# A change to a kernel

A Trainium2 kernel in raw Bass. Each change is traced through the code before it is run; then its result is given, and at the end why.

## The inputs

From the reference program:

~~~python
D_MODEL = 1024
BATCH = 1
SEQ = 256
DEPTH = 1
GRID_W = 64
CTX_LEN = 256
N_DA_HEADS = 4
DA_HEAD_DIM = 64
DA_V_DIM = 2 * DA_HEAD_DIM
QK_WIDTH = N_DA_HEADS * 2 * DA_HEAD_DIM
ATTN_WIDTH = N_DA_HEADS * DA_V_DIM
N_FOURIER_GROUPS = 4
FOURIER_GROUP_DIM = 128
FOURIER_WIDTH = N_FOURIER_GROUPS * FOURIER_GROUP_DIM
MIX_WIDTH = ATTN_WIDTH + FOURIER_WIDTH
IN_PROJ_WIDTH = 2 * QK_WIDTH + ATTN_WIDTH + FOURIER_WIDTH
ROPE_THETA = 10000.0
ROPE_AXIS_DIM = DA_HEAD_DIM // 2
Q_BLOCK = 128
N_GROUPS = 4
EXPERTS_PER_GROUP = 8
N_EXPERTS = N_GROUPS * EXPERTS_PER_GROUP
TOP_K = 2
D_EXPERT = 512
MOE_BLOCK = 128
N_MOD = 6
EPS = 1e-6
DEPTH_2 = 2
N_MIXERS = 4
D_FF = 2816
REL_BUCKETS = 32
REL_MAX_DIST = 2048
REL_HEADS = 8
A_HEADS = 8
A_HEAD_DIM = D_MODEL // A_HEADS
IDX_HEADS = 8
IDX_DIM = 64
TOPK_MAX = 256
A_SPLITS = (D_MODEL, 2 * D_MODEL, 3 * D_MODEL,
            3 * D_MODEL + IDX_HEADS * IDX_DIM,
            3 * D_MODEL + IDX_HEADS * IDX_DIM + IDX_DIM)
def setup_inputs(seed=0):
    out = dict(first_inputs(seed))
    for name, value in second_inputs(seed + 1).items():
        if name != "x":
            out[name + "_2"] = value
    return out
def setup_inputs(seed=0):
    import zlib
    import numpy as np
    out = dict(_drawn_inputs(seed))
    spreads = {}
    factors = {'g_mix_norm': 2.755,
     'lambda_q1': 3.524,
     'lambda_k1': 5.768,
     'g_subln': 3.322,
     'b_router_group': 5.204,
     'b_router_expert': 5.559,
     'b_b_in_2': 3.993,
     'b_ln_g_2': 3.439,
     'b_ln_b_2': 8.0,
     'g_ffn_norm': 3.057,
     'b_b_sp_2': 3.297}
    for name, (base, spread) in spreads.items():
        noise = np.random.default_rng([zlib.crc32(name.encode()), seed]).standard_normal(out[name].shape)
        drawn = base * np.exp(spread * noise) if base else spread * noise
        out[name] = __import__('jax').numpy.asarray(drawn.astype(out[name].dtype))
    for name, factor in factors.items():
        out[name] = (out[name] * factor).astype(out[name].dtype)
    return out
~~~

## The kernel

This version passes the check below. Parts that the changes do not touch are left out, as marked.

~~~python
import math
from contextlib import ExitStack
import numpy as np
import concourse.bass as bass
from concourse import mybir
ALU = mybir.AluOpType
ACT = mybir.ActivationFunctionType
F32 = mybir.dt.float32
F32R = mybir.dt.float32r
AX_X = mybir.AxisListType.X
P = 128
D = 1024
KT = D // P
T = 256
# ... lines 15 to 17 left out
UW = 256
RING = 4
SPLIT = 3
# ... lines 21 to 49 left out
U_ADA1 = 0
U_IN = U_ADA1 + 8
U_ADA2 = U_IN + 8
# ... lines 53 to 71 left out
def split_of(u):
    if U_IN <= u < U_ADA2:
        return u - U_IN
    return u - U_OUT + 8 if u >= U_OUT else None
def unit_of(v):
    return v + U_IN if v < 8 else v - 8 + U_OUT
# ... lines 78 to 128 left out
def build(nc, x, c, ctx, c_ctx, w_ada, b_ada, g_mix_norm, g_ffn_norm, w_in, lambda_q1, lambda_k1,
# ... lines 130 to 134 left out
    with stack:
# ... lines 136 to 139 left out
        ring = sb("ring", [P, RING, KT * UW])
        xT = sb("xT", [P, KT, T])
        scr_at = nc.sbuf_base
        scr = sb("scr", [P, KT * T])
        hT = scr[:, :].rearrange("p (k t) -> p k t", k=KT)
        split_at = nc.sbuf_base
        w_hi, w_lo = sb("w_hi", [P, SPLIT, KT * UW], F32R), sb("w_lo", [P, SPLIT, KT * UW], F32R)
        h_at = nc.sbuf_base
        h_both = sb("h_both", [P, KT, 2, T], F32R)
        h_hi, h_lo = h_both[:, :, 0, :], h_both[:, :, 1, :]
# ... lines 150 to 152 left out
        gated = sb("gated", [P, 6 * 512])
        con = sb("con", [P, NCONST])
        cols = sb("cols", [P, 2 * P])
# ... lines 156 to 162 left out
        accf = acc[:, :, :].rearrange("p k t -> p (k t)")
# ... lines 164 to 171 left out
        dft_ccos, dft_csin = const("dft_ccos"), const("dft_csin")
        causal = const("causal").rearrange("p (t n) -> p t n", t=TT)
        buckets = const("buckets")
        groups = const("groups")
        before, slots = const("before"), const("slots")
        blocks, within = const("blocks"), const("within")
        used = [0]
        def area(n, at=None):
            if at is None:
                at = used[0]
                used[0] += n
            assert at + n <= 18432, (at, n)
            return arena[:, at:at + n]
        rows1 = scr[:, 0:P]
        rows2 = scr[:, P:2 * P]
        rows3 = scr[:, 2 * P:2 * P + 64]
        rows4 = scr[:, 3 * P:4 * P]
        ada_b = cols[:, 0:48]
        g_mix = cols[:, 48:56]
        g_ffn = cols[:, 56:64]
        g_fin = cols[:, 64:72]
        norm2 = cols[:, 72:120]
        g_fin2 = cols[:, 120:128]
        c_cols = cols[:, 128:144]
        bu_cols = cols[:, 144:168]
        lng_cols = cols[:, 168:192]
        lnb_cols = cols[:, 192:216]
        sub_col = cols[:, 216:217]
        lam_cols = cols[:, 217:221]
        NR2 = 16 + 24 + 24 + 24 + 1
# ... lines 202 to 207 left out
        csil = gated[:, 1536:1536 + 32 * KT].rearrange("p (k j) -> p k j", j=32)
# ... lines 209 to 221 left out
        weights_in = [sem(f"weights_in{i}") for i in range(RING)]
        unit_done = sem("unit_done")
        consts_in, rows_in, x_in, ctx_in = sem("consts_in"), sem("rows_in"), sem("x_in"), sem("ctx_in")
# ... lines 225 to 229 left out
        first_hi, first_lo = sem("first_hi"), sem("first_lo")
        vec_ps, cols_ready, csil_ready = sem("vec_ps"), sem("cols_ready"), sem("csil_ready")
        reldist_sb, reldist_out = sem("reldist_sb"), sem("reldist_out")
        rel_ps = sem("rel_ps")
        x_ps, ctx_ps, x_ready, ctx_ready = sem("x_ps"), sem("ctx_ps"), sem("x_ready"), sem("ctx_ready")
# ... lines 235 to 237 left out
        sq_ready, ss_ready, std_ready = sem("sq_ready"), sem("ss_ready"), sem("std_ready")
# ... lines 239 to 244 left out
        w_hi_ready, w_lo_ready, h_hi_ready, h_lo_ready = (sem("w_hi_ready"), sem("w_lo_ready"), sem("h_hi_ready"),
                                                          sem("h_lo_ready"))
# ... lines 247 to 334 left out
        ring_flat = ring[:, :, :].rearrange("p r n -> p (r n)")
# ... lines 336 to 341 left out
        rank = gated[:, 2816:2880].rearrange("p (t e) -> p t e", t=TT)
        r_rank = gated[:, 2816:2880].rearrange("p (t e) -> p e t", t=TT)
        over = gated[:, 2880:2944].rearrange("p (t e) -> p t e", t=TT)
        most = gated[:, 2944:2945]
        fb_sil, fb_prod, fb_hid = (gated[:, 512 * q:512 * q + 512].rearrange("p (m t) -> p m t", m=2)
# ... lines 347 to 381 left out
        affB = gated[:, 0:BT * P].rearrange("p (k t) -> p k t", k=BT)
        sqB = scr
        sil = gated[:, 0:1024].rearrange("p (b m t) -> p b m t", b=2, m=2)
        hid = gated[:, 1024:2048].rearrange("p (b m t) -> p b m t", b=2, m=2)
        spb = scr[:, 0:512].rearrange("p (j t k) -> p j t k", j=2, t=2)
# ... lines 387 to 390 left out
        head_diag = [gated[:, 512 + 512 * j:1024 + 512 * j] for j in range(2)]
        std_heads, r_heads = gated[:, 2560:2568], gated[:, 2568:2576]
        nbias, sums, rsum = (sm(16).rearrange("p (s m) -> p s m", m=2) for _ in range(3))
        reltab = sb("reltab", [32, HEADS2])
        reldist = gated[0:HEADS2, 0:512]
        rstd_ctx, std_ctx = gated[:, 1024:1024 + T], gated[:, 1280:1280 + T]
        mod_rows = gated[:, 2048:2560]
        rows2d = lambda v: v.rearrange("(r q) -> r q", q=P)
        ROWS = [(rows1[0:48, :], rows2d(b_ada[0])), (rows1[48:56, :], rows2d(g_mix_norm[0])),
                (rows1[56:64, :], rows2d(g_ffn_norm[0])), (rows1[64:72, :], rows2d(g_final)),
                (rows1[72:120, :], norm_g_2.rearrange("l n (r q) -> (l n r) q", q=P)),
                (rows1[120:128, :], rows2d(final_g_2)),
                (rows2[0:24, :], rows2d(b_b_in_2[0, 0:BH])), (rows2[24:48, :], rows2d(b_ln_g_2[0])),
                (rows2[48:72, :], rows2d(b_ln_b_2[0])), (rows2[72:73, :], g_subln),
                (rows3[0:1, :], lambda_q1), (rows3[1:2, :], lambda_q2),
                (rows3[2:3, :], lambda_k1), (rows3[3:4, :], lambda_k2), (reltab[:, :], rel_table_2)]
        N_ROWS = len(ROWS)
        C_ROWS = [(rows4[0:8, :], rows2d(c[0])), (rows4[8:16, :], rows2d(c_ctx))]
# ... lines 409 to 431 left out
        def slot_cols(u, w=UW):
            return ring[:, u % RING, 0:KT * w].rearrange("p (k f) -> p k f", k=KT)
        def slot_wide(u):
            return ring[:, u % RING, :].rearrange("p (k f) -> p k f", k=KT // 2)
        def wide_of(view, lo, half):
            return view[:, half * (KT // 2):(half + 1) * (KT // 2), lo:lo + 2 * UW]
        def slot_rows(u):
            return ring[:, u % RING, :].rearrange("p (k f) -> p k f", k=2)
# ... lines 440 to 445 left out
        def halves(hi, v, w=UW, rows=False):
            a = hi[:, v % SPLIT, :]
            return a.rearrange("p (k f) -> p k f", k=2) if rows else a[:, 0:KT * w].rearrange("p (k f) -> p k f", k=KT)
        def landed(eng, u, i=None):
            n = 16 * (u // RING + 1)
            eng.wait_ge(weights_in[u % RING], n if i is None else i * (16 * TURN // RING) + n)
        TAIL = split_of(U_A + 2)
        def split_high(v, i=None):
# ... lines 454 to 462 left out
            nc.scalar.activation(w_hi[:, v % SPLIT, 0:n], ring[:, u % RING, 0:n], ACT.Copy).then_inc(w_hi_ready, 1)
        def split_low(v, i=None, eng=nc.vector):
# ... lines 465 to 468 left out
            eng.tensor_tensor(w_lo[:, v % SPLIT, 0:n], ring[:, u % RING, 0:n],
                              w_hi[:, v % SPLIT, 0:n].bitcast(F32), ALU.subtract).then_inc(w_lo_ready, 1)
# ... lines 471 to 486 left out
        def _(sp):
# ... lines 488 to 498 left out
            def fetch(u, dst, src, i=None):
                vacant(u, i)
                sp.dma_start(dst, src).then_inc(weights_in[u % RING], 16)
# ... lines 502 to 522 left out
            for a in range(8):
                fetch(U_ADA1 + a, ring[:, (U_ADA1 + a) % RING, :], ada_v[0, a])
            for a in range(2):
                fetch(U_IN + a, slot_cols(U_IN + a), in_v[a])
            sp.dma_start(c_rows, ctx[0].rearrange("(t p) d -> p t d", p=P)).then_inc(ctx_in, 16)
            for a in range(2, 8):
                fetch(U_IN + a, slot_cols(U_IN + a), in_v[a])
            for a in range(16):
                fetch(U_ADA2 + a, ring[:, (U_ADA2 + a) % RING, :], ada_v[1 + a // KT, a % KT])
# ... lines 532 to 583 left out
            with sp.If(sp.value_load(flag[0:1, 0:1], min_val=0, max_val=1)):
                sp.wait_ge(spread_done, NP)
                with sp.Fori(0, NE) as i:
                    for half in range(2):
                        sp.wait_ge(fb_down, i * 2 + (half + 1))
                        sp.dma_start(fb_w[:, 0, :].rearrange("p (k f) -> p k f", k=KT), gate_v[half, i]).then_inc(fb_in, 16)
                        sp.dma_start(fb_w[:, 1, :].rearrange("p (k f) -> p k f", k=KT), up_v[half, i]).then_inc(fb_in, 16)
                        sp.dma_start(fb_w[:, 2, :].rearrange("p (k f) -> p k f", k=2), down_v[half, i]).then_inc(fb_in, 16)
            feed(0)
            for a, lo in enumerate(A_UNITS):
                u = U_A + a
                if a == 2:
                    vacant(u)
                    tail = slot_cols(u, 136)
                    sp.dma_start(tail[:, :, 0:64], ain_v[:, :, lo:lo + 64]).then_inc(weights_in[u % RING], 16)
# ... lines 599 to 622 left out
        def _(pe):
# ... lines 624 to 626 left out
            def split(u, i=None):
                v = split_of(u)
                pe.wait_ge(w_lo_ready, v + 1 if i is None else i * TURN + (v + 1))
                return v
            def triple(dst, w, x, first, last):
                mm(dst, w[0], x[0], start=first, stop=False, skip_group_check=True)
                mm(dst, w[0], x[1], start=False, stop=False, skip_group_check=True)
                return mm(dst, w[1], x[0], start=False, stop=last, skip_group_check=True)
            def project3(dst, v, fresh=None, ks=range(KT), opens=True, closes=True, src=(h_hi, h_lo)):
                wh, wl = halves(w_hi, v), halves(w_lo, v)
                for k in ks:
                    if fresh is not None:
                        pe.wait_ge(h_lo_ready, fresh + k + 1)
                    for m in range(2):
                        f = slice(m * P, (m + 1) * P)
                        last = triple(dst[:, m * T:(m + 1) * T], (wh[:, k, f], wl[:, k, f]),
                                      (src[0][:, k, :], src[1][:, k, :]), opens and k == ks[0] and m == 0, closes and k == ks[-1])
                return last
            def high_terms(dst, w, x, first):
                mm(dst, w[0], x[0], start=first, stop=False, skip_group_check=True)
                return mm(dst, w[1], x[0], start=False, stop=False, skip_group_check=True)
            def halves_apart(banks, v):
                wh, wl = halves(w_hi, v), halves(w_lo, v)
                for m in range(2):
                    f = slice(m * P, (m + 1) * P)
                    for k in range(KT):
                        mm(banks[:, m, :], wh[:, k, f], h_both[:, k, :, :], start=k == 0, stop=False,
                           skip_group_check=True)
                        last = mm(banks[:, m, T:2 * T], wl[:, k, f], h_hi[:, k, :], start=False, stop=k == KT - 1,
                                  skip_group_check=True)
                return last
            def first_halves_apart(banks, v, fresh):
                wh, wl = halves(w_hi, v), halves(w_lo, v)
                for k in range(KT):
                    pe.wait_ge(h_hi_ready, fresh + k + 1)
                    for m in range(2):
                        f = slice(m * P, (m + 1) * P)
                        mm(banks[:, m, 0:T], wh[:, k, f], h_hi[:, k, :], start=k == 0, stop=False, skip_group_check=True)
                        mm(banks[:, m, T:2 * T], wl[:, k, f], h_hi[:, k, :], start=False, stop=False,
                           skip_group_check=True)
                for k in range(KT):
                    pe.wait_ge(h_lo_ready, fresh + k + 1)
                    for m in range(2):
                        last = mm(banks[:, m, T:2 * T], wh[:, k, m * P:(m + 1) * P], h_lo[:, k, :], start=False,
                                  stop=k == KT - 1, skip_group_check=True)
                return last
            def first_project3(dst, v, fresh):
                wh, wl = halves(w_hi, v), halves(w_lo, v)
                for k in range(KT):
                    pe.wait_ge(h_hi_ready, fresh + k + 1)
                    for m in range(2):
                        f = slice(m * P, (m + 1) * P)
                        high_terms(dst[:, m * T:(m + 1) * T], (wh[:, k, f], wl[:, k, f]), (h_hi[:, k, :],), k == 0 and m == 0)
                for k in range(KT):
                    pe.wait_ge(h_lo_ready, fresh + k + 1)
                    for m in range(2):
                        last = mm(dst[:, m * T:(m + 1) * T], wh[:, k, m * P:(m + 1) * P], h_lo[:, k, :], start=False,
                                  stop=k == KT - 1, skip_group_check=True)
                return last
            def wide(v):
                return tuple(h[:, v % SPLIT, :].rearrange("p (k f) -> p k f", k=KT // 2) for h in (w_hi, w_lo))
            def wide_rows3(banks, v, half, fresh=None):
                wh, wl = wide(v)
                for t in range(TT):
                    r = slice(t * P, (t + 1) * P)
                    for j in range(KT // 2):
                        k = half * (KT // 2) + j
                        if fresh is not None and t == 0:
                            pe.wait_ge(h_hi_ready, fresh + k + 1)
                        mm(banks[t], h_hi[:, k, r], wh[:, j, :], start=k == 0, stop=False, skip_group_check=True)
                        last = mm(banks[t], h_hi[:, k, r], wl[:, j, :], start=False, stop=False, skip_group_check=True)
                        if fresh is None:
                            last = mm(banks[t], h_lo[:, k, r], wh[:, j, :], start=False, stop=False, skip_group_check=True)
                if fresh is not None:
                    for t in range(TT):
                        r = slice(t * P, (t + 1) * P)
                        for j in range(KT // 2):
                            k = half * (KT // 2) + j
                            if t == 0:
                                pe.wait_ge(h_lo_ready, fresh + k + 1)
                            last = mm(banks[t], h_lo[:, k, r], wh[:, j, :], start=False, stop=False, skip_group_check=True)
                return last
            def project_rows3(dst, v, src=(h_hi, h_lo)):
                wh, wl = halves(w_hi, v), halves(w_lo, v)
                for t in range(TT):
                    r = slice(t * P, (t + 1) * P)
                    for k in range(KT):
                        last = triple(dst[:, t * UW:(t + 1) * UW], (src[0][:, k, r], src[1][:, k, r]),
                                      (wh[:, k, :], wl[:, k, :]), t == 0 and k == 0, k == KT - 1)
# ... lines 716 to 722 left out
            def norm(n, bank, o=None):
                o = wk[:, bank, 0:T] if o is None else o
                sq = scr[:, :].rearrange("p (k t) -> p k t", k=KT)
                for k in range(KT):
                    if k % 2 == 0:
                        pe.wait_ge(sq_ready, 4 * n + k // 2 + 1)
                    last = mm(o, ones, sq[:, k, :], start=(k == 0), stop=(k == KT - 1))
                last.then_inc(ss_ready, 1)
# ... lines 731 to 740 left out
            def ada_rows(u, k, bank):
                arrived(u)
                for gr in range(ADA_GROUPS):
                    last = mm(accf[32 * gr:32 * gr + 32, bank * 512:(bank + 1) * 512], csil[:, k, :],
                              ring[:, u % RING, gr * 512:(gr + 1) * 512], start=(k == 0), stop=(k == KT - 1),
                              skip_group_check=True)
                last.then_inc(unit_done, 1)
            def ada_sum(bank):
                pe.wait_ge(ada_part, KT)
                products = ring[:, (U_ADA2 + KT - 1) % RING, :]
                for q in range(2 * ADA_GROUPS):
                    at = bank * 512 + q % 2 * 256
                    mm(accf[16 * (q - q % 2):16 * (q - q % 2) + 32, at:at + 256], ones[:, 0:32],
                       products[:, q * 256:(q + 1) * 256], start=True, stop=True, skip_group_check=True).then_inc(unit_done, 1)
# ... lines 755 to 758 left out
                    last = mm(accf[:, at:at + 8], mod_rows[:, m * P:(m + 1) * P], sel, start=True, stop=True)
                last.then_inc(modcol_ps, 1)
            wkf = wk[:, :, :].rearrange("p b (c t) -> p (b c) t", t=T)
            pe.wait_ge(consts_in, 16)
            pe.wait_ge(c_in, 32)
            nc.tensor.transpose(accf[:, 0:16], rows4[0:16, :], ident[0:16, 0:16]).then_inc(c_ps, 1)
            pe.wait_ge(x_in, 16)
            for t in range(TT):
                for k in range(KT):
# ... lines 768 to 783 stand in the diff
            g = [0]
            def group(fill, ends_unit=False):
                n = g[0]
                if n >= 2:
                    pe.wait_ge(grp_out, n - 1 if n < FRONT else n - 3)
# ... lines 789 to 798 stand in the diff
            pe.wait_ge(mod_ready, 1)
            for t in range(TT):
                for k in range(KT):
                    last = nc.tensor.transpose(acc[:, k, t * P:(t + 1) * P], c_rows[:, t, k * P:(k + 1) * P], ident)
            last.then_inc(ctx_ps, 1)
            v = split(U_IN + 1)
            group(lambda b: project3(b, v), ends_unit=True)
            norm(1, 0, accf[:, 0:T])
            pe.wait_ge(lamp_ready, 1)
            mm(accf[:, 1024:1026], ones[0:64, :], lam_prod[0:64, :], start=True, stop=True).then_inc(lam_ps, 1)
            for a in range(2, 4):
                v = split(U_IN + a)
                group(lambda b: project3(b, v))
            pe.wait_ge(tables_in, 16)
            mm(accf[0:HEADS2, 512:1024], reltab[:, :], buckets[0:32, :], start=True, stop=True).then_inc(rel_ps, 1)
            def rotate(r):
# ... lines 815 to 817 left out
                elif r == 1:
                    pe.wait_ge(reldist_sb, 1)
                elif r == 2:
# ... lines 821 to 825 left out
            for a in range(2, 4):
                group(lambda b: project3(b, split_of(U_IN + a), src=hc), ends_unit=True)
                rotate(2 * a - 4)
                rotate(2 * a - 3)
            def v_of_tokens(a):
                v = split(U_IN + a)
                group(lambda b: project_rows3(b, v))
            def v_of_context(a):
                v = split_of(U_IN + a)
                group(lambda b: project_rows3(b, v, src=hc), ends_unit=True)
            def fourier_in(a):
                v = split(U_IN + a)
# ... lines 838 to 868 left out
            def ada_third(a):
                ada_rows(U_ADA2 + KT + a, a, 1)
# ... lines 871 to 898 left out
            def head_cols(j):
                pe.wait_ge(exp_ready, 8)
                pe.wait_ge(sub_sq, j + 1)
                for q in range(4):
                    last = mm(wk[:, j, q:q + 1], scr[:, j * 512 + q * P:j * 512 + (q + 1) * P], ones[:, 0:1],
# ... lines 904 to 911 left out
            for s in range(8):
# ... lines 913 to 919 left out
                elif s == 1:
                    v_of_context(5)
                elif s == 2:
                    fourier_in(6)
                elif s == 3:
                    fourier_in(7)
                elif s == 4:
# ... lines 927 to 930 left out
                elif s == 5:
                    ada_third(1)
                    fourier_tokens(1, 2)
                elif s == 6:
# ... lines 935 to 950 left out
            def mixed(a):
                v, dst = split(U_OUT + a), accf[:, a * 512:(a + 1) * 512]
                if a == 0:
                    project3(dst, v, ks=(4, 5, 6, 7, 0, 1), closes=False)
                    pe.wait_ge(mix_lo_ready, 3)
                    project3(dst, v, ks=(2, 3), opens=False).then_inc(unit_done, 1)
                else:
                    project3(dst, v).then_inc(unit_done, 1)
# ... lines 959 to 967 left out
            project3(accf[:, 1536:2048], split(U_OUT + 3)).then_inc(unit_done, 1)
            def router(ks):
                for k in ks:
                    for t in range(TT):
                        last = mm(wk[:, 1, 64 * t:64 * t + 36], xT[:, k, t * P:(t + 1) * P], wra[:, k, :],
                                  start=(k == 0 and t == 0), stop=(k == KT - 1), skip_group_check=True)
# ... lines 974 to 978 left out
            for t in range(TT):
                mm(wk[:, 2, t:t + 1], sq_some[:, t * P:(t + 1) * P], ones[:, 0:1], start=(t == 0), stop=False,
                   skip_group_check=True)
            pe.wait_ge(sq_ready, 12)
            for k in (6, 7):
                for t in range(TT):
                    last = mm(wk[:, 2, t:t + 1], scr[:, k * T + t * P:k * T + (t + 1) * P], ones[:, 0:1], start=False,
                              stop=(k == 7), skip_group_check=True)
# ... lines 987 to 1001 left out
            def gather(p, i, half):
                b = 1
                if half and p == 0:
                    b = 2
                elif half:
# ... lines 1007 to 1010 left out
                for q in range(4):
                    for t in range(TT):
                        last = mm(wk[:, b, q * P:(q + 1) * P], h2[:, t, 4 * half + q, :], pick_at[:, t, :],
# ... lines 1014 to 1022 left out
            def scatter(p):
                for m in range(KT):
                    last = mm(acc[:, m, :], y_rows[:, m * P:(m + 1) * P], spread[:, p % 2, :],
                              start=(p == 0 and m % 2 == 0), stop=True, skip_group_check=True)
                last.then_inc(spread_done, 1)
            def expert_pair(p, i):
# ... lines 1029 to 1035 left out
                for s in range(4):
# ... lines 1037 to 1040 left out
                    for q in range(4):
                        k = 4 * (s % 2) + q
                        for j in range(2):
                            own = slice(j * SLOTS, (j + 1) * SLOTS)
                            last = mm(wk[own, s // 2, :], xg[:, p % 2, k, own], ex_slot(s, j)[:, q * DE:(q + 1) * DE],
                                      start=(k == 0), stop=(k == KT - 1), skip_group_check=True)
# ... lines 1047 to 1085 left out
            with pe.If(pe.value_load(flag[0:1, 0:1], min_val=0, max_val=1)):
# ... lines 1087 to 1092 left out
                for k in range(KT):
                    last = mm(wk[:, 3, 0:T], ones, scr[:, k * T:(k + 1) * T], start=(k == 0), stop=(k == KT - 1))
                last.then_inc(fb_norm, 1)
                pe.wait_ge(fb_norm, 6)
                with pe.Fori(0, NE) as i:
                    for half in range(2):
                        n = i * 2 + (half + 1)
                        pe.wait_ge(fb_in, i * 96 + 48 * (half + 1))
# ... lines 1101 to 1105 left out
                        for k in range(2):
                            for m in range(KT):
                                last = mm(acc[:, m, :], w[:, k, m * P:(m + 1) * P], fb_hid[:, k, :],
                                          start=False, stop=True, skip_group_check=True)
                        last.then_inc(fb_down, 1)
            def down3(v, x, opens, ends=False):
                wh, wl = halves(w_hi, v, rows=True), halves(w_lo, v, rows=True)
                for m, k in ([(m, k) for m in range(KT) for k in range(2)] if ends else
                             [(m, k) for k in range(2) for m in range(KT)]):
                    f = slice(m * P, (m + 1) * P)
                    last = triple(acc[:, m, :], (wh[:, k, f], wl[:, k, f]), (x[0][:, k, :], x[1][:, k, :]),
                                  opens and k == 0 and m % 2 == 0, True)
# ... lines 1118 to 1120 left out
            def swiglu(u0, c0, ch0, n, j_norm, before_last=None):
                fresh = KT * (j_norm + 1)
                def gate_up(u, ch, i):
                    for j in range(2):
                        v = split(u + j, i)
# ... lines 1126 to 1129 left out
                        if ch == 0 and j == 0 and i is None:
                            last = first_halves_apart(banks, v, fresh)
# ... lines 1132 to 1136 left out
                def down(u, ch, i):
                    v = split(u, i)
# ... lines 1139 to 1163 left out
            def aunit(a):
                v = split(U_A + a)
                group(lambda b: project3(b, v), ends_unit=True)
# ... lines 1167 to 1171 left out
            v = split(U_A)
# ... lines 1173 to 1175 left out
            def tail(b):
                v = split(U_A + 2)
                wh, wl = halves(w_hi, v, 136), halves(w_lo, v, 136)
                for k in range(KT):
                    triple(b[:, 0:T], (wh[:, k, 0:P], wl[:, k, 0:P]), (h_hi[:, k, :], h_lo[:, k, :]),
                           k == 0, k == KT - 1)
                for t in range(TT):
                    r = slice(t * P, (t + 1) * P)
                    for k in range(KT):
                        last = triple(b[:, T + 8 * t:T + 8 * t + 8], (h_hi[:, k, r], h_lo[:, k, r]),
                                      (wh[:, k, P:P + 8], wl[:, k, P:P + 8]), k == 0, k == KT - 1)
# ... lines 1187 to 1203 left out
            for a in range(11, 15):
                if a in (11, 13):
                    banks = bank_pair()
                wide_rows3(banks, split(U_A + a), (a - 11) % 2).then_inc(unit_done, 1)
# ... lines 1208 to 1246 left out
            for a in range(4):
                last = project3(accf[:, a * 512:(a + 1) * 512], split(U_AOUT + a), src=(mix_hi, mix_lo))
# ... lines 1249 to 1257 left out
            def close_rows(banks, pair):
                for t in range(TT):
                    last = mm(banks[t], std_parts[:, t * P:(t + 1) * P], bin_parts[:, pair * 512:(pair + 1) * 512],
                              start=False, stop=True, skip_group_check=True)
# ... lines 1262 to 1265 left out
            for a in range(4):
                if a % 2 == 0:
                    first_banks.append(bank_pair())
                wide_rows3(first_banks[-1], split(U_B + a), a % 2, 5 * KT if a < 2 else None).then_inc(unit_done, 1)
# ... lines 1270 to 1278 left out
            for a in range(4, 12):
                if a % 2 == 0:
                    banks = bank_pair()
                wide_rows3(banks, split(U_B + a), a % 2).then_inc(unit_done, 1)
# ... lines 1283 to 1295 left out
            for a in range(12):
                v = split(U_B + 12 + a)
                group(lambda b: project3(b, v), ends_unit=True)
# ... lines 1299 to 1304 left out
            for a in range(12):
                v = split(U_BOUT + a)
# ... lines 1307 to 1311 left out
            norm(9, 0)
# ... lines 1313 to 1320 left out
        def _(act):
            chain = [0]
            def link(ins):
                chain[0] += 1
                ins.then_inc(act_step, 1)
                act.wait_ge(act_step, chain[0])
            A = nc.scalar.activation
            act.dma_start(con[:, 0:FIRST], consts[:, 0:FIRST]).then_inc(consts_in, 16)
            for dst, src in C_ROWS:
                act.dma_start(dst, src).then_inc(c_in, 16)
            for dst, src in ROWS:
                act.dma_start(dst, src).then_inc(rows_in, 16)
# ... lines 1333 to 1342 stand in the diff
                    act.wait_ge(modcol_ps, b)
                A(mod_rows, accf[:, bank * 512:(bank + 1) * 512], ACT.Copy).then_inc(modrow_ready, 1)
            def square(n, src, c, after=None):
                if after is not None:
                    act.wait_ge(after[0], after[1] + after[2] * (c + 1))
                A(scr[:, 2 * c * T:(2 * c + 2) * T], src[:, 2 * c:2 * c + 2, :].rearrange("p k t -> p (k t)"),
                  ACT.Square).then_inc(sq_ready, 1)
            def root(n, ps, dst=std):
                act.wait_ge(ss_ready, n + 1)
                A(dst[:, 0:T], ps, ACT.Sqrt, bias=eps_col, scale=1.0 / D).then_inc(std_ready, 1)
            def norm(n, src, bank, after=None, last_split=None):
                for c in range(4):
                    square(n, src, c, after)
                root(n, wk[:, bank, 0:T])
                if last_split is not None:
                    split_high(last_split)
            def fold(j, gcol, before=lambda c: None):
                for c in range(4):
                    before(c)
                    act.wait_ge(resid_ready, 4 * (j + 1) + c + 1)
                    for k in (2 * c, 2 * c + 1):
                        A(h_hi[:, k, :], xT[:, k, :], ACT.Copy, scale=gcol[:, k:k + 1]).then_inc(h_hi_ready, 1)
                    square(j + 3, xT, c)
                    if j == 0:
                        for k in (2 * c, 2 * c + 1):
                            last = A(sq2[:, k * T:(k + 1) * T], xT[:, k, :], ACT.Square, scale=g_fin[:, k:k + 1])
                        last.then_inc(y_done, 1)
            def fold_root(j, o):
                act.wait_ge(ss_ready, j + 4)
                n = T + TT if j in (1, 4) else T
                if j == 0:
                    A(std3, o[:, T:2 * T], ACT.Sqrt, bias=eps_col, scale=1.0 / D)
                A(std[:, 0:n], o[:, 0:n], ACT.Sqrt, bias=eps_col if j else eps2_col, scale=1.0 / D).then_inc(std_ready, 1)
            act.wait_ge(x_ready, 1)
# ... lines 1377 to 1382 stand in the diff
            act.wait_ge(mod_ready, 1)
            act.wait_ge(x_scaled, 1)
            def scaled_high(k):
                A(h_hi[:, k, :], hT[:, k, :], ACT.Identity, bias=mod[:, k, 0:1],
                  scale=a_mix[:, 0, k:k + 1]).then_inc(h_hi_ready, 1)
            for k in range(KT // 2):
                scaled_high(k)
            A(w_hi[:, 0, KT * UW // 2:], ring[:, U_IN % RING, KT * UW // 2:], ACT.Copy).then_inc(w_hi_ready, 1)
            for k in range(KT // 2, KT):
                scaled_high(k)
# ... lines 1393 to 1403 left out
            def take(dst, unit=None, two=False, scale=1.0):
                b = bank(unit)
                A(dst, b.rearrange("p (k t) -> p k t", k=2) if two else b, ACT.Copy, scale=scale).then_inc(grp_out, 1)
            def half(a, n=2):
                return a.rearrange("p k t -> p (k t)") if len(a.shape) == 3 else a
            take(half(raw[:, 0:2, :]), U_IN, scale=-(HD1 ** -0.5))
            act.wait_ge(ctx_ps, 1)
            for c in range(4):
                last = A(cT[:, 2 * c:2 * c + 2, :].rearrange("p k t -> p (k t)"), accf[:, c * 512:(c + 1) * 512], ACT.Copy)
# ... lines 1413 to 1416 left out
            take(half(raw[:, 2:4, :]), U_IN + 1, scale=-(HD1 ** -0.5))
# ... lines 1418 to 1424 left out
            for j in range(2):
                take(half(raw[:, 4 + 2 * j:6 + 2 * j, :]))
            act.wait_ge(rel_ps, 1)
            A(reldist[:, :], accf[0:HEADS2, 512:1024], ACT.Copy).then_inc(reldist_sb, 1)
            act.wait_ge(reldist_sb, 1)
            act.dma_start(reldist_dram, reldist[:, :]).then_inc(reldist_out, 16)
            for j in range(2):
                take(kT[:, 2 * j:2 * j + 2, 0:CTX], U_IN + 2 + j, two=True)
# ... lines 1433 to 1437 left out
            def take_own(pair):
                b = bank()
                A(half(mixT[:, 4 + 2 * pair:6 + 2 * pair, :]), b, ACT.Copy)
                A(h_hi[:, 4 + 2 * pair:6 + 2 * pair, :], b.rearrange("p (k t) -> p k t", k=2), ACT.Copy).then_inc(grp_out, 1)
# ... lines 1442 to 1449 left out
            def turned(s):
# ... lines 1451 to 1454 left out
                A(attnT[:, h % 2, :, t * P:(t + 1) * P],
                  accf[:, 0:512].rearrange("p (k t) -> p k t", k=4),
                  ACT.Copy).then_inc(at_ready, 1)
            def head_out(h):
                act.wait_ge(pv_ps, h + 1)
                A(heads_o[:, h, :], accf[:, 1536 + (h % 2) * T:1536 + (h % 2 + 1) * T], ACT.Copy).then_inc(pv_ready, 1)
            def head_square(j):
                act.wait_ge(pv_ready, 2 * j + 2)
                A(scr[:, j * 512:(j + 1) * 512], heads_o[:, 2 * j:2 * j + 2, :].rearrange("p h t -> p (h t)"),
# ... lines 1464 to 1468 left out
            take(vv[:, 0:2, 0:UW], U_IN + 4, two=True)
            split_high(7)
            for s in range(8):
# ... lines 1472 to 1478 left out
                elif s == 1:
                    take(vv[:, 0:2, UW:2 * UW], U_IN + 5, two=True)
                elif s in (2, 3):
                    take(ff[:, :, (s - 2) * UW:(s - 1) * UW], U_IN + 4 + s, two=True)
                elif s == 4:
                    mod_row(1, U_ADA2 + KT, 1)
                    take_tokens(0)
                elif s == 5:
                    take_tokens(1, 2)
                elif s == 6:
                    head_square(0)
                    take_tokens(3)
            for pair in range(2):
                take(half(frT[:, 2 * pair:2 * pair + 2, :]))
# ... lines 1493 to 1499 left out
            for j in range(2):
                act.wait_ge(sub_done, j + 1)
                A(h_hi[:, 2 * j:2 * j + 2, :], mixT[:, 2 * j:2 * j + 2, :], ACT.Copy).then_inc(mix_hi_ready, 1)
# ... lines 1503 to 1509 left out
            A(bias_rt, wk[:, 2, 64:100], ACT.Copy)
            A(arena[:, 7048:7064], wk[:, 2, 128:144], ACT.Copy).then_inc(rt_side, 1)
# ... lines 1512 to 1515 left out
            def rows_of(t):
                act.wait_ge(h2_ps, t + 1)
                A(h2[:, t, :, :], accf[:, t * D:(t + 1) * D].rearrange("p (q k) -> p k q", k=KT),
                  ACT.Copy).then_inc(h2_ready, 1)
# ... lines 1520 to 1523 left out
            def gathered(p, i, half):
                n = 2 * p + half + 1
                act.wait_ge(xg_ps, n if i is None else i * 4 + n)
                b = 2 if half and p == 0 else 1
                for q in range(4):
                    n = 4 * half + q
# ... lines 1530 to 1532 left out
            def expert_pair(p, i):
# ... lines 1534 to 1541 left out
                A(y_rows[:, 0:512], wk[:, 2, :], ACT.Copy).then_inc(y_ready, 1)
# ... lines 1543 to 1549 left out
            with act.If(act.value_load(flag[0:1, 0:1], min_val=0, max_val=1)):
                for c in range(4):
                    last = A(scr[:, 2 * c * T:(2 * c + 2) * T], xT[:, 2 * c:2 * c + 2, :].rearrange("p k t -> p (k t)"),
# ... lines 1553 to 1561 left out
                A(gT[0:NE, :], wk[0:NE, 2, 0:T], ACT.Copy).then_inc(gt_sb, 1)
# ... lines 1563 to 1573 left out
            def swiglu(u0, c0, n, j_norm):
# ... lines 1575 to 1582 left out
                def high(ch, i):
                    act.wait_ge(hidden_ready, c0 + ch + 1 if i is None else i * LOOP + (c0 + ch + 1))
                    A(hid_hi[:, ch % 2, :, :], hid[:, ch % 2, :, :], ACT.Copy).then_inc(hid_hi_ready, 1)
                def low_half(ch, i, up):
# ... lines 1587 to 1591 left out
                    A((gate_low, up_low)[up], wk[:, 2 * up:2 * up + 2, T:2 * T],
                      ACT.Copy).then_inc((gate_copied, up_copied)[up], 1)
# ... lines 1594 to 1637 left out
            for pair in range(2):
                split_high(VA + 12 + 2 * pair)
                for t in range(TT):
                    A(vA[:, t, pair * 512:(pair + 1) * 512], bank(U_A + 12 + 2 * pair), ACT.Copy,
# ... lines 1642 to 1652 left out
            def a_turned(h):
# ... lines 1654 to 1656 left out
                A(ptA[:, h % 2, :, :].rearrange("p k t -> p (k t)"), wk[:, 2 + h % 2, :], ACT.Copy).then_inc(apt_ready, 1)
            def a_out(h):
                act.wait_ge(apv_ps, h + 1)
                o = accf[:, (h % 2) * 512:(h % 2) * 512 + T]
                A(mixA[:, h, :], o, ACT.Copy)
                A(mix_hi[:, h, :], o, ACT.Copy).then_inc(apv_ready, 1)
# ... lines 1663 to 1680 left out
            A(wspT.rearrange("p g t -> p (g t)"), wk[:, 0:2, :].rearrange("p b n -> p (b n)"), ACT.Copy).then_inc(wsp_ready, 1)
# ... lines 1682 to 1688 left out
            A(std_hi, std[:, 0:T], ACT.Copy).then_inc(std_high, 1)
            act.wait_ge(binrow_in, 16)
            A(bin_hi, binrow, ACT.Copy).then_inc(bin_high, 1)
            act.wait_ge(rstd_ready, 5)
            split_high(VB + 1)
            for pair in range(6):
# ... lines 1695 to 1698 left out
                if pair == 1:
                    act.wait_ge(w1_ps, 1)
                    A(wsum.rearrange("p g t -> p (g t)"), accf[:, 0:1024], ACT.Copy).then_inc(w1_ready, 1)
# ... lines 1702 to 1704 left out
            def pair_high(q):
# ... lines 1706 to 1708 left out
                A(hid_hi[:, q % 2, :, :], uB[:, 2 * q:2 * q + 2, :], ACT.Copy).then_inc(hid_hi_ready, 1)
# ... lines 1710 to 1737 left out
            norm(9, xT, 0, (resid_ready, 28, 1))
            act.wait_ge(fin_ps, 1)
            A(fin[:, 0:D], accf[:, 0:D], ACT.Copy).then_inc(fin_sb, 1)
            act.wait_ge(fin_ps, 2)
            A(fin[:, D:2 * D], accf[:, D:2 * D], ACT.Copy).then_inc(fin_sb, 1)
        @block.gpsimd
        def _(pool):
            def low(dst, src, hi, ready):
                nc.gpsimd.tensor_tensor(dst, src, hi.bitcast(F32), ALU.subtract).then_inc(ready, 1)
# ... lines 1747 to 1758 left out
            pool.wait_ge(unit_done, U_IN + 1)
# ... lines 1760 to 1772 left out
            low(h_lo[:, 4:8, :], mixT[:, 4:8, :], h_hi[:, 4:8, :], mix_lo_ready)
# ... lines 1774 to 1787 left out
        def _(dve):
# ... lines 1789 to 1798 left out
            V.tensor_copy(xT[:, :, :].rearrange("p k t -> p (k t)"), wk[:, :, :].rearrange("p b n -> p (b n)")).then_inc(x_ready, 1)
            dve.wait_ge(cols_ready, 3)
            V.tensor_tensor(lam_prod[0:64, :], lam_cols[0:64, 0:2], lam_cols[0:64, 2:4], ALU.mult).then_inc(lamp_ready, 1)
# ... lines 1802 to 1822 left out
            def norm(n, src, dst, gcol):
                dve.wait_ge(std_ready, n + 1)
                link(V.reciprocal(rstd[:, 0:T], std[:, 0:T]))
                for k in range(KT):
                    V.scalar_tensor_tensor(dst[:, k, :], src[:, k, :], gcol[:, k:k + 1], rstd[:, 0:T],
                                           ALU.mult, ALU.mult).then_inc(h_scaled, 1)
            half = KT * UW // 2
            def shifted(k):
                return V.tensor_scalar(hcT[:, k, :], hT[:, k, :], a_mix[:, 0, k:k + 1], mod[:, k, 0:1], ALU.mult, ALU.add)
            def shifted_low(k):
# ... lines 1833 to 1851 stand in the diff
            split_low(3)
            dve.wait_ge(std_ready, 2)
            dve.wait_ge(h_lo_ready, KT)
            link(V.reciprocal(rstd_ctx, std_ctx))
            for k in range(KT):
                V.scalar_tensor_tensor(hcT[:, k, :], cT[:, k, :], a_mix[:, 1, k:k + 1], rstd_ctx,
                                       ALU.mult, ALU.mult).then_inc(h_scaled, 1)
            for k in range(KT):
                dve.wait_ge(h_shifted, k + 1)
                V.scalar_tensor_tensor(hc_lo[:, k, :], hcT[:, k, :], mod[:, k, 1:2], hc_hi[:, k, :].bitcast(F32),
                                       ALU.add, ALU.subtract).then_inc(h_scaled, 1)
            dve.wait_ge(lame_ready, 1)
            link(V.tensor_tensor(neg_lam, lam_exp[:, 1:2], lam_exp[:, 0:1], ALU.subtract))
            link(V.tensor_scalar(neg_lam, neg_lam, -LAMBDA_INIT, None, ALU.add))
            split_low(4)
            def ada_product(k):
                w = ring[:, (U_ADA2 + k) % RING, :]
# ... lines 1869 to 1871 left out
                else:
                    dve.wait_ge(ada_part, k)
                    V.scalar_tensor_tensor(w, w, csil[:, k, 0:1], ring[:, (U_ADA2 + k - 1) % RING, :],
# ... lines 1875 to 1903 left out
            for s in range(8):
# ... lines 1905 to 1907 left out
                elif s in (2, 3):
                    ada_product(2 * s - 1)
                    ada_product(2 * s)
                elif s == 4:
# ... lines 1912 to 1929 left out
            def heads_low(j):
                own = slice(2 * j, 2 * j + 2)
                dve.wait_ge(mix_hi_ready, j + 1)
                V.tensor_tensor(h_lo[:, own, :], mixT[:, own, :], h_hi[:, own, :].bitcast(F32),
                                ALU.subtract).then_inc(mix_lo_ready, 1)
# ... lines 1935 to 1959 left out
            for a in range(4):
                if a == 3:
                    dve.wait_ge(sq_ready, 11)
                    link(V.tensor_tensor(sq_some, scr[:, 0:2 * T], scr[:, 2 * T:4 * T], ALU.add))
                    link(V.tensor_tensor(sq_some, sq_some, scr[:, 4 * T:6 * T], ALU.add))
# ... lines 1965 to 1992 left out
            V.tensor_tensor(less[:, :, 32:36], lg[:, :, 0:4], wide(gmax, 4), ALU.subtract)
# ... lines 1994 to 2003 left out
            V.tensor_tensor(less[:, :, 0:32], padded[:, :, 0:32], t8[:, :, 0:1].to_broadcast([P, TT, 32]),
                            ALU.subtract).then_inc(rt_exp, 1)
# ... lines 2006 to 2037 left out
            def turned_pick(p, i):
                dve.wait_ge(spread_ps, p + 1 if i is None else i * 2 + (p + 1))
                V.tensor_copy(spread[:, p % 2, :], wk[:, 0, 0:T])
                for j in range(2):
                    own = slice(j * SLOTS, (j + 1) * SLOTS)
# ... lines 2043 to 2070 left out
            with dve.If(dve.value_load(flag[0:1, 0:1], min_val=0, max_val=1)):
# ... lines 2072 to 2079 left out
                with dve.Fori(0, NE) as i:
                    for half in range(2):
                        n = i * 2 + (half + 1)
# ... lines 2083 to 2090 left out
            def fold_low(j, c, gcol):
                for k in (2 * c, 2 * c + 1):
                    dve.wait_ge(h_hi_ready, KT * (j + 1) + k + 1)
                    V.scalar_tensor_tensor(h_lo[:, k, :], xT[:, k, :], gcol[:, k:k + 1], h_hi[:, k, :].bitcast(F32),
                                           ALU.mult, ALU.subtract).then_inc(h_lo_ready, 1)
# ... lines 2096 to 2391 left out
~~~

## The check

Each version is built for the chip and then run in the instruction-level simulator with its race detector on. The run must end, and the outputs must be finite and agree with the reference within bounds. A version can fail by a data race, a semaphore race, a deadlock, NaN or inf, wrong values, a read of memory that it has not written, or a refusal by the build. The simulator fills memory that was never written with NaN and refuses most reads of bytes that still belong to an earlier tile.

## Change 1, to the kernel above

~~~diff
--- before.py
+++ after.py
@@ -768,16 +768,14 @@
                     last = nc.tensor.transpose(wkf[:, k, t * P:(t + 1) * P], x_rows[:, t, k * P:(k + 1) * P], ident)
             last.then_inc(x_ps, 1)
             pe.wait_ge(csil_ready, 1)
-            for a in range(2):
+            for a in range(4):
                 ada_rows(U_ADA1 + a, a, 3)
+            pe.wait_ge(x_ready, 1)
+            norm(0, 0)
             pe.wait_ge(rows_in, 16 * N_ROWS)
             nc.tensor.transpose(accf[:, 16:16 + P], rows1, ident)
             nc.tensor.transpose(accf[:, 16 + P:NR2 + P], rows2[0:NR2 - 16, :], ident[0:NR2 - 16, 0:NR2 - 16])
             nc.tensor.transpose(accf[0:64, 256:260], rows3[0:4, :], ident[0:4, 0:4]).then_inc(vec_ps, 1)
-            for a in range(2, 4):
-                ada_rows(U_ADA1 + a, a, 3)
-            pe.wait_ge(x_ready, 1)
-            norm(0, 0)
             for a in range(4, 8):
                 ada_rows(U_ADA1 + a, a, 3)
             ada_cols(0)
@@ -789,10 +787,22 @@
                 fill(group_bank(n)).then_inc(unit_done if ends_unit else grp_ps, 1)
                 g[0] += 1
             def first_unit(b):
-                pe.wait_ge(first_lo, 1)
-                project3(b, 0, fresh=0, ks=range(KT // 2), closes=False)
-                split(U_IN)
-                return project3(b, 0, fresh=0, ks=range(KT // 2, KT), opens=False)
+                wh, wl = halves(w_hi, 0), halves(w_lo, 0)
+                for k in range(KT):
+                    if k == 0:
+                        pe.wait_ge(first_lo, 1)
+                    elif k == KT // 2:
+                        split(U_IN)
+                    pe.wait_ge(h_hi_ready, k + 1)
+                    for m in range(2):
+                        f = slice(m * P, (m + 1) * P)
+                        high_terms(b[:, m * T:(m + 1) * T], (wh[:, k, f], wl[:, k, f]), (h_hi[:, k, :],), k == 0 and m == 0)
+                for k in range(KT):
+                    pe.wait_ge(h_lo_ready, k + 1)
+                    for m in range(2):
+                        last = mm(b[:, m * T:(m + 1) * T], wh[:, k, m * P:(m + 1) * P], h_lo[:, k, :], start=False,
+                                  stop=k == KT - 1, skip_group_check=True)
+                return last
             pe.wait_ge(std_ready, 1)
             group(first_unit, ends_unit=True)
             pe.wait_ge(ctx_in, 16)
@@ -1333,10 +1343,6 @@
             act.wait_ge(c_ps, 1)
             act.wait_ge(const_set, 2)
             A(csil[:, :, 0:2], accf[:, 0:16].rearrange("p (j k) -> p k j", j=2), ACT.Silu).then_inc(csil_ready, 1)
-            act.wait_ge(vec_ps, 1)
-            A(cols[:, 0:P], accf[:, 16:16 + P], ACT.Copy).then_inc(cols_ready, 1)
-            A(cols[:, P + 16:P + NR2], accf[:, 16 + P:NR2 + P], ACT.Copy).then_inc(cols_ready, 1)
-            A(lam_cols[0:64, :], accf[0:64, 256:260], ACT.Copy).then_inc(cols_ready, 1)
             def mod_row(b, done, bank):
                 act.wait_ge(unit_done, done)
                 if b:
@@ -1377,6 +1383,10 @@
             for c in range(4):
                 square(0, xT, c)
             root(0, wk[:, 0, 0:T])
+            act.wait_ge(vec_ps, 1)
+            A(cols[:, 0:P], accf[:, 16:16 + P], ACT.Copy).then_inc(cols_ready, 1)
+            A(cols[:, P + 16:P + NR2], accf[:, 16 + P:NR2 + P], ACT.Copy).then_inc(cols_ready, 1)
+            A(lam_cols[0:64, :], accf[0:64, 256:260], ACT.Copy).then_inc(cols_ready, 1)
             mod_row(0, U_ADA1 + 8, 3)
             landed(act, U_IN)
             A(w_hi[:, 0, 0:KT * UW // 2], ring[:, U_IN % RING, 0:KT * UW // 2], ACT.Copy).then_inc(first_hi, 1)
@@ -1833,19 +1843,17 @@
                 dve.wait_ge(h_hi_ready, k + 1)
                 V.tensor_tensor(h_lo[:, k, :], hcT[:, k, :], h_hi[:, k, :].bitcast(F32),
                                 ALU.subtract).then_inc(h_lo_ready, 1)
+            dve.wait_ge(first_hi, 1)
+            V.tensor_tensor(w_lo[:, 0, 0:half], ring[:, U_IN % RING, 0:half], w_hi[:, 0, 0:half].bitcast(F32),
+                            ALU.subtract).then_inc(first_lo, 1)
             dve.wait_ge(x_scaled, 1)
             for k in range(KT):
                 last = shifted(k)
             link(last)
-            dve.wait_ge(first_hi, 1)
-            V.tensor_tensor(w_lo[:, 0, 0:half], ring[:, U_IN % RING, 0:half], w_hi[:, 0, 0:half].bitcast(F32),
-                            ALU.subtract).then_inc(first_lo, 1)
-            for k in range(KT // 2):
-                shifted_low(k)
             dve.wait_ge(w_hi_ready, 1)
             V.tensor_tensor(w_lo[:, 0, half:], ring[:, U_IN % RING, half:], w_hi[:, 0, half:].bitcast(F32),
                             ALU.subtract).then_inc(w_lo_ready, 1)
-            for k in range(KT // 2, KT):
+            for k in range(KT):
                 shifted_low(k)
             split_low(1)
             split_low(2)
~~~

### Trace

1. Hunks in order.
 - PE hunk a: `ada_rows` for a = 0..3, then the `x_ready` wait and `norm(0, 0)`, now precede the `rows_in` wait and the three row transposes. It touches acc bank 3, wk bank 0, scr, accf[:, 16:260], `sq_ready`, `ss_ready` and `vec_ps`.
 - PE hunk b: `first_unit` runs all high terms for k = 0..7, then all `h_lo` terms. It touches one group bank, `first_lo`, `w_lo_ready`, `h_hi_ready` and `h_lo_ready`.
 - ACT hunk a: removes the `vec_ps` wait and the three copies into `cols`.
 - ACT hunk b: puts them back after `root(0, ...)`, before `mod_row(0, ...)`.
 - DVE hunk: the `first_lo` subtraction moves before the `x_scaled` wait, and the eight `shifted_low` calls run together after the second half of `w_lo`.

2. PE hunk a, semaphore cycle? PE `norm(0, 0)` waits for `sq_ready` 1, 2, 3, 4. ACT gives these in `square(0, xT, c)` after `act.wait_ge(x_ready, 1)`. DVE gives `x_ready` on the `V.tensor_copy(xT...)` that stands before `dve.wait_ge(cols_ready, 3)`, so the later cols do not hold it. ACT `root` then waits for `ss_ready` 1, which PE's norm gives before it reaches `rows_in`. ACT next waits for `vec_ps` 1, which PE gives right after. `mod_row(0, U_ADA1 + 8, 3)` waits for `unit_done` 8, which needs ada units 4..7, issued on PE after the transposes. The printed waits form no cycle.

3. PE hunk a, memory. The moved transposes read `rows1`, `rows2` and `rows3`. The definitions are `rows1 = scr[:, 0:P]`, `rows2 = scr[:, P:2 * P]`, `rows3 = scr[:, 2 * P:2 * P + 64]`, that is scr columns 0..127, 128..255 and 256..319. They are filled by the 15 DMAs of `ROWS` (14 of them into scr, the last into `reltab`), issued by ACT and counted on `rows_in`.
 Who else writes scr columns 0..319? `square` writes `scr[:, 2 * c * T:(2 * c + 2) * T]`. With T = 256: c = 0 writes columns 0..511, c = 1 writes 512..1023, c = 3 writes 1536..2047. Trip c = 0 covers rows1, rows2, rows3 and rows4 entirely, on all 128 partitions.

4. What kept them apart before? ACT had `act.wait_ge(vec_ps, 1)` before the squares. `vec_ps` sits on the third transpose, after PE's `rows_in` wait, and matmuls complete in program order. So the squares followed both the DMA landing and the transposes. The removed block carried exactly that wait.
 After the change, ACT's printed sequence is: issue the ROWS DMAs, wait `c_ps` 1, wait `const_set` 2, Silu into csil, define `mod_row` and the other helpers, wait `x_ready` 1, squares. The line numbers up to the Silu are contiguous in print, and the diff shows the rest of the block through `def mod_row`. From the `x_ready` wait to `mod_row(0, ...)` the print is also complete. ACT has no `rows_in` wait of its own there.

5. Could an indirect chain still order the row DMAs before the squares? `c_ps` follows PE waits on `consts_in` 16 and `c_in` 32, neither counting rows. `x_ready` follows `x_ps`, which follows PE's `x_in` 16. Issue of the row DMAs from ACT's own queue gives no landing order: the Trainium skill's DMA page says only the full completion count shows that data has landed. DVE lines 1789 to 1798 are left out, and a `rows_in` wait there would be the only possible cover. None is printed. On the printed lines, the DMA writes to scr columns 0..319 and ACT's square c = 0 write to the same bytes are unordered. That is a write against write race.

6. Even with the rows landed early, what do the transposes read? PE's norm waits for `sq_ready` 4 before its last pairs of chunks, so square c = 0 is complete when PE comes to `nc.tensor.transpose(accf[:, 16:16 + P], rows1, ident)`. If the DMAs landed first, rows1 holds squares of x instead of b_ada and the norm gains; if they landed later, the DMAs corrupt the square sums PE reads for chunk k = 0 (scr 0..255) and k = 1. One of the two is damaged on every schedule. PE's reads of `sq[:, 0, :]` are likewise not ordered with the DMA writes, because PE's `rows_in` wait now follows them.

7. rows4 at scr 384..511 is also covered by c = 0. Its transpose raises `c_ps`, which ACT awaits before the squares, so rows4 stays sound.

8. PSUM in hunk a. The transposes write accf 16..143, 144..216 and 256..259, all bank 0 of acc. The ada rows write bank 3 (columns 1536..2047). ACT's Silu read of accf 0..15 ends at `csil_ready`, awaited before them. norm(0) writes wk bank 0 after `x_ready`, so DVE's read of wk is complete. ACT's three reads of acc bank 0 stand before `mod_row`, while PE's intervening ada rows use bank 3. The bank used by `ada_cols` is not printed.

9. `first_unit`. k = 0 waits for `first_lo` 1 and `h_hi_ready` 1; k = 4 calls `split(U_IN)`, waiting for `w_lo_ready` 1; k = 7 waits for `h_hi_ready` 8. The low loop waits for `h_lo_ready` 1..8. Start is set only for k = 0, m = 0. It clears the bits of the whole bank, so m = 1 first overwrites its own columns 256..511. The sum has the same three terms per k and m as `triple`, and this closes sound.

10. DVE hunk. `first_hi` comes from ACT after `mod_row(0, ...)` and `landed(act, U_IN)`, before ACT waits for `x_scaled`, so waiting for `first_hi` earlier makes no cycle with the printed ACT lines. `w_hi_ready` 1 follows four `scaled_high` calls, none of which needs DVE's shifted values. `shifted_low(k)` reads hcT after `link(last)`, and `h_hi` after `h_hi_ready` k + 1. PE's low loop waits for each. No fault appears.

11. cols readers. DVE keeps `cols_ready` 3, now given later. Its moment moves past ss_ready, while the `x_ready` copy is ahead of it. This closes for order, though the contents are spoiled by step 6.

12. Weighing. The squares overlay the row staging in scr, and the removed wait was the only printed guard. The unordered DMA write against ACT's square is met first, and a race detector is expected to report it. Should a hidden wait order the landing, or the detector stay silent, the outcome would be wrong norm gains and biases. The forecast is a data race, with wrong values as the runner-up.

Verdict before the run: it fails with a data race (chance of passing: 3 in 100).

### Result

The version failed with a data race.

~~~text
RaceCondition: Single-core race (core 0)
WRITE(scr) without proper synchronization with prior op WRITE(scr) that updates rows_in to 16, but this WRITE only waited on rows_in >= 0. The prior op is SDMA packets on HWDGE queue of Activation (qActDynamicHW) engines 0,1,2,3,4,5,6,7,8,9,10,11,12,13,14,15 (#3 on engine 0).
Prior Instruction I-9334 : ACT DMACopy out=[dt.float32@scr_set:[[2048, 48], [1, 128]]] in=[dt.float32@in_b_ada_dram_set:[[128, 48], [1, 128]]] queue=qActDynamicHW mode=Copy oob_is_err=True cce_op=AluOpType.bypass single_packet=False ant_dge_precooked=True  update:S[rows_in]+=16
Current Instruction I-9353 : ACT Activation wait:S[x_ready]>=1 out=[dt.float32@scr_set:[[2048, 128], [1, 512]]] in=[dt.float32@xT_set:[[2048, 128], [1, 512]], 0, 1, 0] func=ActivationFunctionType.Square  update:S[sq_ready]++1
~~~

## Trying a fix

Steps 3 to 5 found this fault: the prior write is a DMA of `b_ada` into `rows1`, the current one square c = 0, which waited only for `x_ready`. A repair can put landing and row transposes before the squares; `vec_ps` carries both. Other staging space would rest on left-out uses.

~~~diff
--- before.py
+++ after.py
@@ -771,10 +771,10 @@
             for a in range(4):
                 ada_rows(U_ADA1 + a, a, 3)
-            pe.wait_ge(x_ready, 1)
-            norm(0, 0)
             pe.wait_ge(rows_in, 16 * N_ROWS)
             nc.tensor.transpose(accf[:, 16:16 + P], rows1, ident)
             nc.tensor.transpose(accf[:, 16 + P:NR2 + P], rows2[0:NR2 - 16, :], ident[0:NR2 - 16, 0:NR2 - 16])
             nc.tensor.transpose(accf[0:64, 256:260], rows3[0:4, :], ident[0:4, 0:4]).then_inc(vec_ps, 1)
+            pe.wait_ge(x_ready, 1)
+            norm(0, 0)
             for a in range(4, 8):
                 ada_rows(U_ADA1 + a, a, 3)
@@ -1381,8 +1381,8 @@
                 A(std[:, 0:n], o[:, 0:n], ACT.Sqrt, bias=eps_col if j else eps2_col, scale=1.0 / D).then_inc(std_ready, 1)
             act.wait_ge(x_ready, 1)
+            act.wait_ge(vec_ps, 1)
             for c in range(4):
                 square(0, xT, c)
             root(0, wk[:, 0, 0:T])
-            act.wait_ge(vec_ps, 1)
             A(cols[:, 0:P], accf[:, 16:16 + P], ACT.Copy).then_inc(cols_ready, 1)
             A(cols[:, P + 16:P + NR2], accf[:, 16 + P:NR2 + P], ACT.Copy).then_inc(cols_ready, 1)
~~~

`vec_ps` 1 now precedes every square, and PE raises it after the full `rows_in` count and before `norm(0, 0)`, so no cycle appears. All four ada units still come first, and the `cols` copies still follow `root`. The remaining risk is acc bank 0, read later by ACT: `ada_cols(0)` likely waits for `modrow_ready`, given after those copies. The regrouped `first_unit` and DVE work have not yet been exercised to the end. Chance of passing: 88 in 100.

The patched version passed the check.

The pass confirms that landing, transposes, squares is a sufficient order; the patched version was not run on a chip. The patch cures the fault, but gives up `norm(0, 0)` ahead of the row transposes. The later `cols` copies, `first_unit` and the DVE order remain, none tested alone. "waited only for `x_ready`" holds for the instruction's own wait; ACT had already waited for `c_ps` and `const_set`. The forecast's `modrow_ready` wait in `ada_cols(0)` is a guess at left-out lines.

## Why change 1 failed

The case is decided by a rule from the Trainium skill's page "DMA: Bandwidth & Descriptors": a DMA's data has landed only once its full semaphore count has arrived, and being issued earlier on ACT does not put its writes before those of ACT's later instructions.

Before the change, `act.wait_ge(vec_ps, 1)` ahead of the squares protected both the landing and the transposes' reads.

A chip would be exposed too (not run): an early landing lets squares overwrite gains and biases before the transposes, and a landing between the squares and the norm's reads spoils the sums.

The trace in hindsight. The forecast was right, and steps 3 to 5 decided it.

Step 6 is false in "One of the two is damaged on every schedule". If the row DMAs land after PE's norm has read the squares, the sums are intact, and PE's later `rows_in` wait lets the transposes read intact rows.

Steps 11 and 12 carry this error on: the contents of `cols` are spoiled only where the rows land before the squares. Step 5 is wrong to call a wait in the left-out DVE lines "the only possible cover": the DMA that raises `x_in` is not printed either, and a `rows_in` wait ahead of it would also have ordered the squares. The message settles both doubts: the Square knew only `rows_in` >= 0. Steps 9 and 10 found `first_unit` and the DVE move sound, and the patched version, which keeps both, agrees in the simulator.

To carry over. When a wait is moved behind other work on an engine, list the DMA landings, reads and writes that it ordered, then compare the bytes of all views of the buffers that the newly earlier instructions read or write, and ask for each overlap whether another wait still orders it.
